# A change to a kernel

A Trainium2 kernel in raw Bass. Each change is traced through the code before it is run; then its result is given, and at the end why.

## The inputs

From the reference program:

~~~python
D_MODEL = 1024
BATCH = 1
SEQ = 512
DEPTH = 1
N_META = 16
EPS = 1e-6
DA_HEADS = 4
DA_HEAD_DIM = 64
DA_V_DIM = 2 * DA_HEAD_DIM
DA_WIDTH = DA_HEADS * DA_V_DIM
ROPE_THETA = 500000.0
ROPE_DIM = DA_HEAD_DIM // 4
Q_BLOCK = 128
GLA_HEADS = 4
GLA_DK = 64
GLA_DV = 128
GLA_WIDTH = GLA_HEADS * GLA_DV
GLA_GATE_RANK = 16
GLA_TAU = 16.0
GLA_CHUNK = 64
MIX_WIDTH = DA_WIDTH + GLA_WIDTH
IN_SIZES = (DA_HEADS * 2 * DA_HEAD_DIM, DA_HEADS * 2 * DA_HEAD_DIM, DA_WIDTH, GLA_HEADS * GLA_DK, GLA_HEADS * GLA_DK, GLA_WIDTH, GLA_WIDTH, GLA_GATE_RANK, GLA_GATE_RANK)
IN_WIDTH = sum(IN_SIZES)
PEER_HEADS = 8
PEER_NKEYS = 128
PEER_EXPERTS = PEER_NKEYS * PEER_NKEYS
PEER_KEY_DIM = 128
PEER_TOPK = 16
PEER_BLOCK = 256
POOL_WINDOWS = (2, 4, 8, 16)
POOL_GROUPS = len(POOL_WINDOWS)
POOL_WIDTH = D_MODEL
POOL_GROUP = POOL_WIDTH // POOL_GROUPS
SGU_CHUNK = 128
SGU_WIDTH = D_MODEL
SGU_HEADS = 8
SGU_HEAD_DIM = SGU_WIDTH // SGU_HEADS
N_BRANCHES = 2
D_FF = 2816
CONV_WIDTH = 3
def setup_inputs(seed=0):
    out = dict(first_inputs(seed))
    for name, value in second_inputs(seed + 1).items():
        if name != "x":
            out[name + "_2"] = value
    return out
def setup_inputs(seed=0):
    import zlib
    import numpy as np
    out = dict(_drawn_inputs(seed))
    spreads = {}
    factors = {'da_subln_w': 9.078,
     'gla_gate_b_f': 2.71,
     'gla_gate_b_b': 2.886,
     'gla_norm_w': 12.014,
     'final_norm_w': 7.257,
     'pool_scale_2': 8.485,
     'sgu_norm_2': 30.489,
     'b_spatial_2': 10.177,
     'conv_b_2': 4.41,
     'ple_norm_2': 200.0,
     'ln2_w': 12.604,
     'ffn_norm_2': 3.987}
    for name, (base, spread) in spreads.items():
        noise = np.random.default_rng([zlib.crc32(name.encode()), seed]).standard_normal(out[name].shape)
        drawn = base * np.exp(spread * noise) if base else spread * noise
        out[name] = jnp.asarray(drawn.astype(out[name].dtype))
    for name, factor in factors.items():
        out[name] = (out[name] * factor).astype(out[name].dtype)
    return out
~~~

## The kernel

This version passes the check below. Parts that the changes do not touch are left out, as marked.

~~~python
from contextlib import ExitStack
import concourse.bass as bass
import numpy as np
from concourse import mybir
P = 128
D = 1024
KC = D // P
T = 512
TT = T // P
M = 16
TM = T + M
HEADS = 4
# ... lines 13 to 17 left out
PH = 8
TOP = 16
NK = 128
# ... lines 21 to 28 left out
SLOTS = 4
# ... lines 30 to 32 left out
N_U = 48
N_POOL = N_U + NK
N_WP = N_POOL + 8
# ... lines 36 to 51 left out
    _at += _n
NVEC = _at
XL = 4
GRP = 4
GROUPS = NK // GRP
# ... lines 57 to 62 stand in the diff
TURN = 2 + WEAVE
WOVEN = WEAVE * PH
GAP = 4
TILES_AT = WOVEN + 2 * GAP
TILE_U = OCT * 5 // 8
TAIL_AT = TILES_AT + GT * TILE_U
SPILLED = NK - GRP
LOW_POOL = N_PQ + SLOTS - 1
TURN_BANKS = (2, 3, 0)
ROWS = 8
ROWS_G = 4
PICKS = PH * TOP
TURN_PICKS = 15
# ... lines 76 to 82 stand in the diff
        return k % ROWS
    return (k - HEAD_PICKS) % ROWS_G if k < PICKS else (k - PICKS) % ROWS
def row_before(k):
    return max((x for x in range(k) if row_buffer(x) == row_buffer(k)), default=-1)
def row_use(k):
    return row_buffer(k), sum(row_buffer(x) == row_buffer(k) for x in range(k))
assert HEAD_PICKS + GT * TILE_PICKS + TAIL_PICKS == PICKS and PICKS % ROWS == 0
def build(nc, io, out):
# ... lines 91 to 93 left out
    with ctx:
        def sem(name):
            return ctx.enter_context(nc.semaphore(name))
        WORDS = 53200
        arena = ctx.enter_context(nc.sbuf_tensor("arena", [P, WORDS], f32))
        psum = ctx.enter_context(nc.psum_tensor("psum", [P, 8 * 512], f32))
        class Region:
            def __init__(self, start):
                self.at = self.top = start
            def take(self, n, dt=f32):
                words = n if dt in (f32, u32, i32) else (n + 1) // 2
                v = arena[:, self.at:self.at + words]
                self.at += words
                assert self.at <= WORDS, self.at
                return v if dt is f32 else v.bitcast(dt)
        def v3(ap, a):
            return ap.rearrange("p (a b) -> p a b", a=a)
# ... lines 111 to 127 left out
        ring = base.at
        wraw = v3(base.take(SLOTS * D), SLOTS)
        wh = v3(base.take(SLOTS * D, f16), SLOTS)
        wl = v3(base.take(SLOTS * D, f16), SLOTS)
        ring_end, x_parts = base.at, base.at
        xsq = v3(arena[:, base.at:base.at + KC * T], KC)
# ... lines 134 to 136 left out
        FREE = base.at
        r = Region(FREE)
# ... lines 139 to 141 left out
        gtmp = v3(arena[:, r.at:r.at + 5 * T], 5)
        pr = v3(r.take(4 * TM), 4)
        pa = v3(r.take(2 * TM), 2)
        wz_at = Region(r.at)
# ... lines 146 to 154 left out
        z32 = Region(r.at).take(TM)
        gT = v3(arena[:, r.at:r.at + 5 * T], 5)
        otmp = v3(r.take(4 * T), 4)
        first_end = r.at
        r = Region(FREE)
# ... lines 160 to 162 left out
        assert r.at <= FREE + HEADS * (T + TM)
        r = Region(ring)
        kt8, qt8 = (r.take((NLEV - 1) * T) for _ in range(2))
        assert r.at <= ring_end
        KT, QT = ([v[:, i * T:(i + 1) * T] for i in range(NLEV - 1)] + [rtmp[:, j, :]]
                  for j, v in enumerate((kt8, qt8)))
        E = v3(Region(x_parts + HEADS * TM // 2).take(2 * T), 2)
# ... lines 170 to 181 left out
        r = Region(FREE)
# ... lines 183 to 187 left out
        nstd = r.take(P)
        ninv = r.take(P)
        r = Region(FREE)
        idx_tok = v3(r.take(3 * T), 3)
        idxT = v3(r.take(3 * T), 3)
# ... lines 193 to 200 stand in the diff
        r = Region(region_v)
        hots = lambda: [r.take(OCT * P, f16).rearrange("p (g j n) -> p g j n", g=OCT // QUAD, n=QUAD) for _ in range(2)]
        hot_row, hot_slab, hot_high, hot_low = (hots() for _ in range(4))
        assert r.at <= region_g
        r = Region(region_g)
        G = [v3(r.take(P * NT), P) for _ in range(2)]
        act_p = v3(r.take(4 * ND), 4)
        own_tok = psum[:, 6 * 512:8 * 512]
        own_sum = [r.take(D) for _ in range(2)]
        own_at, own_gate, own_dot, own_coef = r.take(PICKS, u32), r.take(PICKS), r.take(PICKS), r.take(PICKS)
        own_rows = v3(r.take(ROWS_G * D), ROWS_G)
        assert r.at <= WORDS
# ... lines 213 to 229 left out
        assert r.at >= region_g + P * NT
        more_rows = v3(r.take((ROWS - ROWS_G) * D), ROWS - ROWS_G)
        assert r.at <= region_g + 2 * P * NT
        assert r.at <= WORDS
        r = Region(region_g)
        vh = v3(r.take(GRP * D, f16), GRP)
        vl = v3(r.take(GRP * D, f16), GRP)
        Ah = v3(r.take(GRP * ND, f16), GRP)
        Al = v3(r.take(GRP * ND, f16), GRP)
        act_s = v3(r.take(GRP * ND), GRP)
        at_s = v3(r.take(2 * ND), 2)
        assert r.at <= region_g + P * NT
        r = Region(FREE)
# ... lines 243 to 246 left out
        t2 = r.at
# ... lines 248 to 250 left out
        wsT = r.take(D)
        bsp = r.take(D)
        mt = r.at
        win.append([r.take(T + 16) for _ in range(2)])
        mtmp = v3(arena[:, mt:mt + 2 * T], 2)
        assert r.at <= WORDS - 5300
        r = Region(FREE)
        ggh, ggl = v3(r.take(FC * T, f16), FC), v3(r.take(FC * T, f16), FC)
        upb = [r.take(T + 2) for _ in range(4)]
        cv = v3(r.take(6 * T), 6)
        prw = v3(r.take(2 * T), 2)
        pth, ptl = v3(r.take(2 * T, f16), 2), v3(r.take(2 * T, f16), 2)
        assert r.at <= WORDS - 5300
        r = Region(FREE)
# ... lines 265 to 272 stand in the diff
        high_cut, low_cut, slab_done = sem("high_cut"), sem("low_cut"), sem("slab_done")
        vslab_in = [sem(f"vslab_in{i}") for i in range(SLOTS)]
        vhigh_cut, vlow_cut = sem("vhigh_cut"), sem("vlow_cut")
        slab_read = sem("slab_read")
        wz_cut = sem("wz_cut")
# ... lines 278 to 284 stand in the diff
                self.eng, self.s, self.n, self.off = eng, s, 0, 0
            def link(self, ins):
                ins.then_inc(self.s, 1)
                self.n += 1
                self.eng.wait_ge(self.s, self.off + self.n)
            def enter(self, off):
                self.off, self.first = off, self.n
            def leave(self, per, times):
                assert self.n - self.first == per, (self.n - self.first, per)
                self.n, self.off = self.first + per * times, 0
# ... lines 295 to 303 left out
        class Norm:
# ... lines 305 to 320 left out
            def act(self, act, meanwhile=lambda: None):
                act.wait_ge(ss_done, self.i + 1)
                nc.scalar.activation(self.std, bank(self.b, TM if self.meta else P), ACT.Sqrt, bias=EPSC,
                                     scale=1.0 / D).then_inc(std_done, 1)
# ... lines 325 to 330 left out
            def sum(self, pe, c):
                first = c == 0
                if self.pooled is not None and c < FIRST:
# ... lines 334 to 336 left out
                    c, first = 0, True
# ... lines 338 to 343 left out
                else:
                    for t in range(TT):
                        last = nc.tensor.matmul(bank(self.b, P), strip[:, 96 - 32 * t:96 - 32 * t + P],
                                                self.sq[:, c, t * P:(t + 1) * P], start=first and t == 0,
# ... lines 348 to 350 left out
            def add_squares(self, pool):
                for c in range(1, FIRST):
# ... lines 353 to 355 left out
                    nc.gpsimd.tensor_tensor(self.sq[:, 0, 0:T], self.sq[:, 0, 0:T], self.sq[:, c, 0:T],
                                            ALU.add).then_inc(squares_added, 1)
# ... lines 358 to 401 left out
        def cut_high(act, g, s):
            act.wait_ge(slab_in[s], g * 16 + 16)
            wait(act, slab_done, g * SLOTS + (s + 1 - SLOTS))
            nc.scalar.activation(wh[:, s, :], wraw[:, s, :], ACT.Copy, scale=WS).then_inc(high_cut, 1)
        def cut_high_scaled(act, g, s):
            act.wait_ge(slab_in[s], g * 16 + 16)
            wait(act, slab_done, g * SLOTS + (s + 1 - SLOTS))
# ... lines 409 to 421 left out
            def upto(self, n):
                while self.n <= min(n, N_END - 1):
                    self.cut(self.eng, self.n // SLOTS, slot(self.n))
                    self.n += 1
# ... lines 426 to 432 left out
        def chunk_pair(pe, n, banks, norm):
            for i in range(2):
                pe.wait_ge(low_cut, n + i + 1)
            for c in range(KC):
                norm.wait_cut(pe, c)
                for i in range(2):
                    last = parts(banks[i], *wslab(slot(n + i), c), xh[:, c, 0:T], xl[:, c, 0:T], c == 0, c == KC - 1)
                    if c == KC - 1:
                        last.then_inc(slab_done, 1)
# ... lines 442 to 447 left out
        def chunk(pe, n, sl, ps, sh=None, slo=None, kc=KC, meta=None, norm=None, half=None, cols=T):
# ... lines 449 to 458 left out
            if half != 0:
                last.then_inc(slab_done, 1)
# ... lines 461 to 497 left out
        hot_slab_out, hot_out, g_done, g_out = sem("hot_slab_out"), sem("hot_out"), sem("g_done"), sem("g_out")
        def sel4(side):
            return sel[:, side, :].rearrange("p (t k a) -> p t k a", t=TT, k=TOP)
        act_stored = [sem(f"act_stored{i}") for i in range(4)]
        act_in = [sem(f"act_in{i}") for i in range(GRP)]
        g_stored, g_in = [sem(f"g_stored{i}") for i in range(2)], [sem(f"g_in{i}") for i in range(2)]
        gelu_out, gated_out, a_cut, expert_done, acc_out = (sem("gelu_out"), sem("gated_out"), sem("a_cut"),
                                                       sem("expert_done"), sem("acc_out"))
        own_turned, own_acted = sem("own_turned"), sem("own_acted")
        own_in = [sem(f"own_in{i}") for i in range(ROWS)]
        own_dotted, own_added = sem("own_dotted"), sem("own_added")
# ... lines 509 to 524 left out
        def pairs(x, odd):
            at = T if odd else P
            return A_at[x].rearrange("p (a b) -> p a b", a=2)[:, :, at:at + P]
# ... lines 528 to 549 left out
        def _(sp):
            sp.dma_start(X[:, :, T:TM], io["metaT"]).then_inc(meta_in, 16)
            for i in range(XL):
                c = slice(i * KC // XL, (i + 1) * KC // XL)
                sp.dma_start(X[:, c, 0:T], io["xT"][:, c, :]).then_inc(x_in[i], 16)
                if i == 0:
                    sp.dma_start(ones, io["ones"]).then_inc(ones_in, 16)
            sp.dma_start(vec, io["vec"]).then_inc(vecs_in, 16)
            for s in range(SLOTS):
                sp.dma_start(wraw[:, s, :], io["w"][s]).then_inc(slab_in[s], 16)
            for dst, name in ((ident, "ident"), (iota, "iota"), (perm, "perm"), (masks, "masks"), (ropec, "ropec"),
                              (ropes, "ropes"), (icnt, "icnt"), (io16, "io16"), (w2[0:DH], "w2"), (wz, "wz"), (strip, "strip"),
                              (steps, "steps"), (strip8, "strip8")):
                sp.dma_start(dst, io[name]).then_inc(consts_in, 16)
            def slabs(lo, hi):
                with sp.Fori(lo // SLOTS, hi // SLOTS) as g:
                    for s in range(SLOTS):
                        sp.wait_ge(low_cut, g * SLOTS + (s + 1 - SLOTS))
                        sp.dma_start(wraw[:, s, :], io["w"][bass.ds(g * SLOTS + s, 1)].rearrange(
                            "a p n -> p (a n)")).then_inc(slab_in[s], 16)
            slabs(SLOTS, N_WO)
            sp.wait_ge(wide_done, HEADS)
            slabs(N_WO, N_PQ + SLOTS)
            sp.wait_ge(res_out, KC)
            sp.dma_start(keysT, io["keysT"]).then_inc(keys_in, 16)
            slabs(N_PQ + SLOTS, N_U + TAIL_AT // SLOTS * SLOTS + 2 * SLOTS)
            sp.wait_ge(g_done, GT * OCT * 2)
            for s in range(SLOTS):
# ... lines 578 to 611 stand in the diff
            sp.dma_start(bsp, io["bsp"].partition_broadcast(P)).then_inc(small_in, 16)
            slabs(N_POOL + SLOTS, N_UP + SLOTS)
            sp.wait_ge(res2_out, KC)
            sp.dma_start(prw, io["pT"]).then_inc(p_in, 16)
            slabs(N_UP + SLOTS, N_END)
            for c in range(KC):
                sp.wait_ge(y_out, c + 1)
                sp.dma_start(out[:, c, :], yout[:, c, :]).then_inc(stored, 16)
            sp.wait_ge(stored, 16 * KC)
        @block.tensor
        def _(pe):
# ... lines 623 to 651 left out
            for part in range(2):
# ... lines 653 to 656 left out
                for g in range(4):
# ... lines 658 to 669 left out
                    last.then_inc(slab_done, 1)
# ... lines 671 to 706 left out
            def turn_over(turn):
                par = turn % 2
# ... lines 709 to 715 left out
                nc.tensor.transpose(psum[0:M, 6 * 512 + par * P:6 * 512 + (par + 1) * P],
                                    pa[:, par, T:TM], ident).then_inc(turn_done, 1)
# ... lines 718 to 883 left out
            def expert_input(e, n, s, b, half=None):
                wait(pe, gelu_out, e - 1)
# ... lines 886 to 919 left out
            def gate_octet(e, b):
                pe.wait_ge(hot_out, e + 1)
                for half in range(2):
                    wait(pe, g_out, e * 2 + (half - 3))
# ... lines 924 to 942 left out
            def expert_output(n, s, first=False, last=False):
                pe.wait_ge(vlow_cut, n + 1)
                pe.wait_ge(a_cut, n + 1)
                if last:
                    pe.wait_ge(own_added, PICKS + 1)
                for c in range(KC):
                    cols = slice(c * P, (c + 1) * P)
                    ins = parts(bank(c, ND), vh[:, s, cols], vl[:, s, cols], Ah[:, s, :], Al[:, s, :], first, last)
                    if last:
                        nc.tensor.transpose(bank(c, P, ND), own_sum[0][:, cols], ident).then_inc(own_turned, 1)
                if not last:
                    ins.then_inc(expert_done, 1)
            pe.wait_ge(g_out, ND // 4)
            pe.wait_ge(gelu_out, NK)
            pe.wait_ge(own_dotted, PICKS)
# ... lines 958 to 974 left out
            for n in range(N_POOL, N_WP):
                wait(pe, zpool_out, n - N_POOL - 3)
# ... lines 977 to 981 left out
            for n in range(N_WP, N_SV):
# ... lines 983 to 991 left out
                last.then_inc(slab_done, 1)
            for half in range(2):
                if half == 1:
                    pe.wait_ge(y_cut, KC)
                for g in range(4):
# ... lines 997 to 1004 left out
                    last.then_inc(slab_done, 1)
# ... lines 1006 to 1060 left out
            def down(f, s, first=False, last=False):
# ... lines 1062 to 1066 left out
                ins.then_inc(slab_done, 1)
# ... lines 1068 to 1080 left out
            for c in range(KC):
# ... lines 1082 to 1090 left out
                last.then_inc(slab_done if c % 4 == 3 else ple_done, 1)
# ... lines 1092 to 1106 left out
        def _(act):
# ... lines 1108 to 1120 left out
            for n in range(N_Q, N_V):
                cuts.upto(n + 3)
                act.wait_ge(slab_done, n + 1)
# ... lines 1124 to 1130 left out
            for part in range(2):
                cuts.upto(N_V + 4 * part + 7)
                act.wait_ge(slab_done, N_V + 4 * part + 4)
# ... lines 1134 to 1139 left out
            for n in range(N_GQ, N_GR):
                cuts.upto(n + 3)
                act.wait_ge(slab_done, n + 1)
# ... lines 1143 to 1181 left out
            for n in range(N_GR, N_WO):
                act.wait_ge(slab_done, n + 1)
                nc.scalar.activation(sgr[:, n - N_GR, :], bank(n % 4), ACT.Sigmoid, scale=ISW).then_inc(sig_out, 1)
            def turn_copy(turn):
                par, t = turn % 2, turn % TT
# ... lines 1187 to 1296 left out
            def query_out(m, n, side):
                act.wait_ge(slab_done, n + 1)
# ... lines 1299 to 1307 left out
            def store_early(e, x, buf=act_p):
                act.wait_ge(gelu_out, e + 1)
                act.dma_start(early[bass.ds(e, 1)].rearrange("a p n -> p (a n)"),
                              buf[:, x, :]).then_inc(act_stored[x], 16)
            def early_gelu(e, n, x, b, k, buf=act_p, before=act_p):
                if 0 < e <= SPILLED:
                    store_early(e - 1, (x - 1) % 4, before)
                act.wait_ge(slab_done, n + 1)
                if e < NK:
                    wait(act, act_stored[x], k * 16)
                nc.scalar.activation(buf[:, x, :], bank(b, ND), ACT.Gelu, scale=ISW).then_inc(gelu_out, 1)
            cuts.cut = cut_high_scaled
            for h in range(PH):
# ... lines 1321 to 1326 left out
                for j in range(WEAVE):
                    e = WEAVE * h + j
                    cuts.upto(n + 2 + j + 3)
                    if j < 2:
# ... lines 1331 to 1337 stand in the diff
                    gate_exp(PH - 1)
                spilled(e)
            for v, b in enumerate(TURN_BANKS):
                act.wait_ge(idx_turned, v + 1)
# ... lines 1342 to 1345 left out
            def tile_turn(t):
                par, e = t % 2, TILES_AT + t * TILE_U
                wait(act, g_stored[par], t // 2 * 16)
                for i in range(OCT):
                    cuts.upto(N_U + e + (i + i // 4 + (i % 4 == 3)) // 2 + 3)
                    for half in range(2):
                        act.wait_ge(g_done, t * (2 * OCT) + (2 * i + half + 1))
                        lo = i * OCT + 4 * half
                        nc.scalar.activation(G[par][:, :, lo:lo + 4],
                                             v3(bank(2 * (i % 2) + half), 4).rearrange("p n i -> p i n"),
                                             ACT.Copy).then_inc(g_out, 1)
                    h = i + i // 4
# ... lines 1358 to 1364 stand in the diff
                act.wait_ge(vslab_in[s], g * 16 + 16)
                wait(act, expert_done, g * GRP + (s + 1 - GRP))
                nc.scalar.activation(vh[:, s, :], vraw[:, s, :], ACT.Copy, scale=WS).then_inc(vhigh_cut, 1)
            def gated_high(g, s):
                act.wait_ge(gated_out, g * GRP + (s + 1))
                nc.scalar.activation(Ah[:, s, :], at_s[:, s % 2, :], ACT.Copy).then_inc(a_high, 1)
            def value_group(g, last=False):
                for s in range(GRP):
                    if s < GRP - 1:
                        value_high(g, s + 1)
                    elif not last:
# ... lines 1376 to 1382 stand in the diff
                if e == TAIL_AT + 5:
# ... lines 1384 to 1390 stand in the diff
                if s == GRP - 1:
                    value_high(1, 0)
                gated_high(0, s)
# ... lines 1394 to 1399 stand in the diff
                n3.square(c)
            n3.act(act)
            for c in range(KC):
                act.wait_ge(final1_out, c + 1)
# ... lines 1404 to 1407 left out
            for n in range(N_POOL, N_WP):
                c = n - N_POOL
                cuts.upto(n + 3)
                act.wait_ge(slab_done, n + 1)
# ... lines 1412 to 1414 left out
            for n in range(N_WP, N_SV):
                cuts.upto(n + 3)
                for c in (2 * (n - N_WP), 2 * (n - N_WP) + 1):
                    if c % 2 == 0:
                        act.wait_ge(slab_done, n + 1)
# ... lines 1420 to 1424 left out
            for half in range(2):
                cuts.upto(N_SV + 4 * half + 7)
                act.wait_ge(slab_done, N_SV + 4 * half + 4)
# ... lines 1428 to 1435 left out
            nc.scalar.activation(vrs[:, 0:TT], vss[:, 0:TT], ACT.Sqrt, bias=EPSC,
                                 scale=1.0 / D).then_inc(vstd_out, 1)
            for n in range(N_SU, N_GA):
                cuts.upto(n + 3)
                act.wait_ge(slab_done, n + 1)
                nc.scalar.activation(U2[:, n - N_SU, :], bank(4 + n % 2), ACT.Gelu, scale=ISW).then_inc(u_out, 1)
            act.wait_ge(sgu_cut, KC)
            for n in range(N_GA, N_WO2):
# ... lines 1444 to 1446 left out
                if i % 2 == 0:
                    act.wait_ge(slab_done, n + 1)
# ... lines 1449 to 1458 left out
            def up_turn(i):
                for pair in range(2):
                    for side in range(2):
                        s = 2 * pair + side
                        cuts.ahead(i + N_UP // SLOTS, s)
                        act.wait_ge(slab_done, i * SLOTS + (N_UP + s + 1))
# ... lines 1465 to 1471 left out
            with act.Fori(1, FC // 2) as i:
# ... lines 1473 to 1486 left out
            def product_out(c):
                if c % 4 == 3:
                    act.wait_ge(slab_done, N_PP + c // 4 + 1)
# ... lines 1490 to 1500 left out
            for n in range(N_PG, N_END):
# ... lines 1502 to 1506 left out
                act.wait_ge(slab_done, n + 1)
# ... lines 1508 to 1514 left out
        def _(dve):
# ... lines 1516 to 1582 left out
            def difference(turn):
                par = turn % 2
# ... lines 1585 to 1592 left out
                nc.vector.scalar_tensor_tensor(out=pa[:, par, :], in0=pr[:, 2 * par, :],
                                               scalar=rz_[:, 0:1], in1=pr[:, 2 * par + 1, :],
                                               op0=ALU.mult, op1=ALU.add).then_inc(diff_done, 1)
# ... lines 1596 to 1645 left out
            for n in range(N_WO, N_PQ):
                cuts.upto(n + 3)
                dve.wait_ge(slab_done, n + 1)
                c = n - N_WO
                nc.vector.scalar_tensor_tensor(out=X[:, c, 0:T], in0=bank(4 + n % 4), scalar=ISW,
                                               in1=X[:, c, 0:T], op0=ALU.mult,
                                               op1=ALU.add).then_inc(res_out, 1)
# ... lines 1653 to 1662 left out
            def choose(head, sc, own):
# ... lines 1664 to 1677 left out
                settled(nc.vector.tensor_tensor(c4, tiles(ts[:, 0, :]).unsqueeze(3).to_broadcast(full),
                                                    tiles(ts[:, 1, :]).unsqueeze(2).to_broadcast(full), ALU.add))
# ... lines 1680 to 1706 left out
                settled(nc.vector.tensor_reduce(gsum[:, 0:TT], g3, AX.X, ALU.add))
# ... lines 1708 to 1711 left out
                for side in range(2):
                    last = nc.vector.tensor_reduce(tiles(idx_tok[:, side, :])[:, :, cols], sel4(side), AX.X, ALU.add)
                settled(last)
                at = slice(head * TOP, (head + 1) * TOP)
                in_tok = slice(ND + head * TOP, ND + (head + 1) * TOP)
                nc.vector.tensor_copy(own_gate[:, at], idx_tok[:, 2, in_tok])
                nc.vector.scalar_tensor_tensor(out=own_at[:, at], in0=idx_tok[:, 0, in_tok], scalar=float(NK),
                                               in1=idx_tok[:, 1, in_tok], op0=ALU.mult,
                                               op1=ALU.add).then_inc(head_done, 1)
            LOWEST = -3.0e38
            def own_dots(lo, n):
                dve.wait_ge(own_turned, 1)
                for k in range(lo, lo + n):
                    b, use = row_use(k)
                    x = own_row(b)
                    dve.wait_ge(own_in[b], use * 16 + 16)
                    nc.vector.tensor_tensor_reduce(out=x, in0=x, in1=own_tok, scale=1.0, scalar=0.0, op0=ALU.mult,
# ... lines 1729 to 1735 stand in the diff
                    dve.wait_ge(own_added, k - 1)
                    ins = nc.vector.scalar_tensor_tensor(out=to, in0=x, scalar=by, in1=to, op0=ALU.mult, op1=ALU.add)
                ins.then_inc(own_added, 1)
            for h in range(PH):
                third = TURN_PICKS // 3
# ... lines 1741 to 1750 left out
            def one_hots(e):
                b = e % 2
                full = [P, OCT // QUAD, P, QUAD]
                col = lambda v: v3(v[:, e * OCT:(e + 1) * OCT], OCT // QUAD).unsqueeze(2).to_broadcast(full)
# ... lines 1755 to 1761 left out
            def tile_turn(t):
                e = TILES_AT + t * TILE_U
                picks = HEAD_PICKS + t * TILE_PICKS
                for i in range(OCT):
                    one_hots(t * OCT + i)
                    if t == 0 and i == 1:
                        dve.wait_ge(low_cut, cuts.n)
                    if i:
                        cuts.upto(N_U + e + (i - 1 + (i - 1) // 4 + ((i - 1) % 4 == 3)) // 2 + 3)
                    elif t:
                        cuts.upto(N_U + e - 1 + 3)
                    if i in TILE_DOTS:
# ... lines 1774 to 1790 stand in the diff
                                        ALU.subtract).then_inc(a_cut, 1)
            def value_low(g, s):
# ... lines 1793 to 1808 stand in the diff
                    dve.wait_ge(own_acted, 1)
# ... lines 1810 to 1833 stand in the diff
                                               op0=ALU.mult, op1=ALU.add).then_inc(acc_out, 1)
            Norm("final1", 0).dve(dve, dst=X, done=final1_out)
            Norm("mixn", 7).dve(dve)
            nc.vector.tensor_scalar(PSC, vec[:, VEC["pscale"]:VEC["pscale"] + KC], ISW, None,
# ... lines 1838 to 1841 left out
            for n in range(N_POOL, N_WP):
                c = n - N_POOL
# ... lines 1844 to 1866 left out
            for n in range(N_SU, N_GA):
# ... lines 1868 to 1872 left out
                nc.vector.scalar_tensor_tensor(
                    out=v3(m, TT), in0=v3(bank(6 + h % 2), TT), scalar=col,
                    in1=bsp[:, h * P:(h + 1) * P].unsqueeze(1).to_broadcast([P, TT, P]), op0=ALU.mult,
                    op1=ALU.add).then_inc(mix_read, 1)
# ... lines 1877 to 1880 left out
            for n in range(N_GA, N_WO2):
# ... lines 1882 to 1884 left out
                if i % 2:
                    dve.wait_ge(slab_done, n + 1)
# ... lines 1887 to 1890 left out
                    if b >= KC:
                        dve.wait_ge(branch_out, b + 1)
                        dchain.link(nc.vector.tensor_tensor(V2[:, c, :], V2[:, c, :], mtmp[:, b % 2, :], ALU.add))
                        cut_onto(V2[:, c, :], yh[:, c, :], yl[:, c, :], m_cut)
            for n in range(N_WO2, N_UP):
                cuts.upto(n + 3)
                dve.wait_ge(slab_done, n + 1)
                c = n - N_WO2
                nc.vector.scalar_tensor_tensor(out=X[:, c, 0:T], in0=bank(n % 4), scalar=ISW,
                                               in1=X[:, c, 0:T], op0=ALU.mult,
                                               op1=ALU.add).then_inc(res2_out, 1)
            Norm("ffnn", 7).dve(dve)
            def conv(i, f, pair, side):
                s = 2 * pair + side
                dst = cv[:, 3 * pair + side, :]
                cw = lambda tap: vec[:, bass.ds(f + (VEC["convw"] + tap * 2 * FC + side * FC), 1)]
                cb = vec[:, bass.ds(f + (VEC["convb"] + side * FC), 1)]
# ... lines 1908 to 1911 left out
                return nc.vector.scalar_tensor_tensor(out=dst, in0=upb[s][:, 0:T], scalar=cw(0), in1=dst,
                                                      op0=ALU.mult, op1=ALU.add)
            def up_turn(i):
                for pair in range(2):
# ... lines 1916 to 1925 left out
                    fi = bass.ds(f, 1)
                    flat = lambda x: x[:, fi, :].rearrange("p a n -> p (a n)")
                    cut_onto(p_, flat(ggh), flat(ggl), ffn_cut)
            first = dchain.n
            up_turn(0)
            per = dchain.n - first
            with dve.Fori(1, FC // 2) as i:
# ... lines 1933 to 1937 left out
            with dve.Fori(1, FC // SLOTS) as i:
# ... lines 1939 to 1944 left out
            dve.wait_ge(slab_done, N_PP)
            for c in range(KC):
                nc.vector.scalar_tensor_tensor(out=X[:, c, 0:T], in0=bank(c), scalar=ISW,
                                               in1=X[:, c, 0:T], op0=ALU.mult,
                                               op1=ALU.add).then_inc(down_out, 1)
            cuts.upto(N_PG + 1)
            Norm("plen", 0).dve(dve)
            for n in range(N_PG, N_END):
# ... lines 1953 to 1957 left out
                nc.vector.tensor_tensor(X[:, c, 0:T], X[:, c, 0:T], ptmp[:, c % 2, :],
                                        ALU.add).then_inc(ple_out, 1)
            Norm("final2", 0).dve(dve, dst=yout, done=y_out)
        @block.gpsimd
        def _(pool):
            nc.gpsimd.memset(EPSC, EPS).then_inc(pool_step, 1)
            nc.gpsimd.memset(z32[0:DH], 1.0).then_inc(pool_step, 1)
            pool.wait_ge(slab_done, N_WO)
# ... lines 1966 to 1983 left out
            def own_fetch(k):
                b, before = row_buffer(k), row_before(k)
                if before >= PICKS:
                    pool.wait_ge(own_added, before - PICKS + 1)
# ... lines 1988 to 1997 stand in the diff
                    n = LOW_POOL + h * TURN + j
                    cut_low_scaled(pool, n // SLOTS, slot(n))
                    if 0 < h < PH - 1:
                        if j == 0 and h == 1:
# ... lines 2002 to 2007 left out
                    elif h == PH - 1 and j >= TURN - ROWS_G:
                        k = HEAD_PICKS + j - (TURN - ROWS_G)
# ... lines 2010 to 2012 left out
            for k in range(HEAD_PICKS + ROWS_G, 2 * PICKS):
# ... lines 2014 to 2017 left out
            for c in range(KC):
# ... lines 2019 to 2024 left out
                for kk in range(c // 2 + 1):
# ... lines 2026 to 2029 left out
                    nc.gpsimd.tensor_tensor(dst[:, lo:16 + T], src[:, lo:16 + T], src[:, lo - w:16 + T - w],
                                            ALU.add).then_inc(window_out, 1)
# ... lines 2032 to 2041 left out
def tables():
# ... lines 2043 to 2059 left out
    for n, s in enumerate(SMALL):
        first = i // (2 * s) * (2 * s) + s - 1
        before = (i[:, None] > i[None]) & (i[:, None] <= first[None])
        behind = (i[:, None] > first[None]) & (i[:, None] <= i[None])
# ... lines 2064 to 2110 left out
    for at, half, side, z in ((0, 0, "f", zf), (32, 1, "b", zb)):
# ... lines 2112 to 2124 left out
def kernel(**inputs):
# ... lines 2126 to 2129 left out
    io = {n: nc.dram_tensor(f"in_{n}", v.shape, mybir.dt.from_np(v.dtype), kind="ExternalInput").ap()
# ... lines 2131 to 2136 left out
~~~

## The check

Each version is built for the chip and then run in the instruction-level simulator with its race detector on. The run must end, and the outputs must be finite and agree with the reference within bounds. A version can fail by a data race, a semaphore race, a deadlock, NaN or inf, wrong values, a read of memory that it has not written, or a refusal by the build. The simulator fills memory that was never written with NaN and refuses most reads of bytes that still belong to an earlier tile.

## Change 1, to the kernel above

~~~diff
--- before.py
+++ after.py
@@ -57,6 +57,7 @@
 NT = 64
 ND = T - P
 GT = ND // NT
+GD = GT - 1
 OCT = 8
 QUAD = 2
 WEAVE = 10
@@ -76,7 +77,7 @@
 HEAD_PICKS = (PH - 2) * TURN_PICKS
 TILE_DOTS = (0, 2, 4, 5, 6)
 TAIL_PICKS = 8
-LEAD = 8
+LEAD = GRP
 TILE_PICKS = len(TILE_DOTS)
 def row_buffer(k):
     if k < HEAD_PICKS:
@@ -193,8 +194,8 @@
         tok16 = v3(idx_tok.rearrange("p a b -> p (a b)")[:, 0:2 * T].bitcast(f16), 4)
         slab16, row16, gateh, gatel = (tok16[:, v, :] for v in range(4))
         iota16 = v3(idx_tok[:, 2, 0:QUAD * P // 2].bitcast(f16), P)
-        GB = [v3(arena[:, FREE + i * GT * GRP * NT:FREE + (i + 1) * GT * GRP * NT], GT) for i in (1, 0)]
-        assert 2 * GT * GRP * NT <= 6 * T
+        GB = [v3(arena[:, FREE + i * GD * GRP * NT:FREE + (i + 1) * GD * GRP * NT], GD) for i in (1, 0)]
+        assert 2 * GD * GRP * NT <= 6 * T
         region_v = r.at
         vraw = v3(r.take(SLOTS * D), SLOTS)
         region_g = r.at
@@ -265,8 +266,11 @@
         pgs = v3(r.take(KC * T), KC)
         yout = v3(r.take(KC * T), KC)
         ptmp = v3(r.take(2 * T), 2)
-        def own_row(b):
-            return own_rows[:, b, :] if b < ROWS_G else more_rows[:, b - ROWS_G, :]
+        v_rows = v3(arena[:, x_parts:x_parts + (ROWS - ROWS_G) * D], ROWS - ROWS_G)
+        def own_row(b, out=False):
+            if b < ROWS_G:
+                return own_rows[:, b, :]
+            return (v_rows if out else more_rows)[:, b - ROWS_G, :]
         consts_in, vecs_in, ones_in, meta_in = sem("consts_in"), sem("vecs_in"), sem("ones_in"), sem("meta_in")
         x_in = [sem(f"x_in{i}") for i in range(XL)]
         slab_in = [sem(f"slab_in{i}") for i in range(SLOTS)]
@@ -278,7 +282,7 @@
         dve_step, act_step, pool_step = sem("dve_step"), sem("act_step"), sem("pool_step")
         def slot(n):
             return n % SLOTS
-        gmat = nc.dram_tensor("gate_matrix", [GT, P, NK * NT], f32, kind="Internal").ap()
+        gmat = nc.dram_tensor("gate_matrix", [GD, P, NK * NT], f32, kind="Internal").ap()
         early = nc.dram_tensor("early_activations", [SPILLED, P, ND], f32, kind="Internal").ap()
         class Chain:
             def __init__(self, eng, s):
@@ -578,34 +582,34 @@
                 n = N_U + TAIL_AT // SLOTS * SLOTS + 2 * SLOTS + s
                 sp.wait_ge(low_cut, n + 1 - SLOTS)
                 sp.dma_start(wraw[:, s, :], io["w"][n]).then_inc(slab_in[s], 16)
-                if s:
-                    sp.dma_start(vraw[:, s - 1, :], io["v"][s - 1]).then_inc(vslab_in[s - 1], 16)
-            sp.dma_start(vraw[:, GRP - 1, :], io["v"][GRP - 1]).then_inc(vslab_in[GRP - 1], 16)
-            for s in g_stored:
-                sp.wait_ge(s, GT // 2 * 16)
-            def load_group(g, par, first=False, acts=True):
+            for s in range(GRP):
+                sp.dma_start(vraw[:, s, :], io["v"][NK - GRP + s]).then_inc(vslab_in[s], 16)
+            sp.wait_ge(g_stored[0], (GD + 1) // 2 * 16)
+            sp.wait_ge(g_stored[1], GD // 2 * 16)
+            def load_group(g, par, first=False):
                 wait(sp, gated_out, (g - 1) * GRP)
-                sp.dma_start(GB[par], gmat[:, :, bass.ds(g * (GRP * NT), GRP * NT)].rearrange(
+                at = NK - GRP if first else (g - 1) * GRP
+                sp.dma_start(GB[par], gmat[:, :, bass.ds(at * NT, GRP * NT)].rearrange(
                     "t p n -> p t n")).then_inc(g_in[par], 16)
+                if first:
+                    return
                 for s in range(GRP):
-                    if not first:
-                        sp.wait_ge(vlow_cut, g * GRP + (s + 1 - GRP))
-                        sp.dma_start(vraw[:, s, :], io["v"][bass.ds(g * GRP + s, 1)].rearrange(
-                            "a p n -> p (a n)")).then_inc(vslab_in[s], 16)
-                    if acts:
-                        if not first:
-                            sp.wait_ge(gated_out, g * GRP + (s + 1 - GRP))
-                        sp.wait_ge(act_stored[s], g * 16 + 16)
-                        sp.dma_start(act_s[:, s, :], early[bass.ds(g * GRP + s, 1)].rearrange(
-                            "a p n -> p (a n)")).then_inc(act_in[s], 16)
+                    sp.wait_ge(vlow_cut, g * GRP + (s + 1 - GRP))
+                    sp.dma_start(vraw[:, s, :], io["v"][bass.ds(at + s, 1)].rearrange(
+                        "a p n -> p (a n)")).then_inc(vslab_in[s], 16)
+                    if not isinstance(g, int) or g > 1:
+                        sp.wait_ge(gated_out, g * GRP + (s + 1 - GRP))
+                    sp.wait_ge(act_stored[s], (g - 1) * 16 + 16)
+                    sp.dma_start(act_s[:, s, :], early[bass.ds(at + s, 1)].rearrange(
+                        "a p n -> p (a n)")).then_inc(act_in[s], 16)
             load_group(0, 0, first=True)
+            load_group(1, 1)
+            with sp.Fori(0, GROUPS // 2 - 2) as o:
+                load_group(o * 2 + 2, 0)
+                load_group(o * 2 + 3, 1)
+            load_group(GROUPS - 2, 0)
             slabs(N_POOL, N_POOL + SLOTS)
-            load_group(1, 1)
-            with sp.Fori(1, GROUPS // 2 - 1) as o:
-                load_group(o * 2, 0)
-                load_group(o * 2 + 1, 1)
-            load_group(GROUPS - 2, 0)
-            load_group(GROUPS - 1, 1, acts=False)
+            load_group(GROUPS - 1, 1)
             sp.wait_ge(acc_out, KC)
             sp.wait_ge(final1_out, KC)
             sp.dma_start(wsT, io["wsT"]).then_inc(small_in, 16)
@@ -1331,7 +1335,7 @@
                         scores_out(m + j, h, h % 2, j)
                     early_gelu(e, n + 2 + j, e % 4, 4 + e % 2, e // 4)
             def spilled(e):
-                cuts.upto(N_U + e + 3)
+                cuts.upto(min(N_U + e + 3, N_POOL - 1))
                 early_gelu(e, N_U + e, e % 4, 4 + e % 2, e // 4)
             for e in range(WOVEN, WOVEN + GAP):
                 if e == WOVEN:
@@ -1358,7 +1362,8 @@
                     if h % 2 or i % 4 == 3:
                         spilled(e + h // 2)
                 act.wait_ge(g_out, t * (2 * OCT) + 2 * OCT)
-                act.dma_start(gmat[t], G[par].rearrange("p i n -> p (i n)")).then_inc(g_stored[par], 16)
+                if t < GD:
+                    act.dma_start(gmat[t], G[par].rearrange("p i n -> p (i n)")).then_inc(g_stored[par], 16)
             for t in range(GT):
                 tile_turn(t)
             def value_high(g, s):
@@ -1376,7 +1381,7 @@
                         value_high(g + 1, 0)
                     gated_high(g, s)
             for e in range(TAIL_AT, NK):
-                cuts.upto(N_U + e + 3)
+                cuts.upto(min(N_U + e + 3, N_POOL - 1))
                 if e == NK - 1:
                     gated_high(0, 0)
                 spilled(e)
@@ -1384,7 +1389,7 @@
                     act.wait_ge(own_dotted, PICKS)
                     nc.scalar.activation(own_coef, own_dot, ACT.Gelu).then_inc(own_acted, 1)
                 if e == NK - GRP - 1:
-                    act.wait_ge(g_stored[0], GT // 2 * 16)
+                    act.wait_ge(g_stored[0], (GD + 1) // 2 * 16)
                 if NK - GRP - 1 <= e < NK - 1:
                     value_high(0, e - (NK - GRP - 1))
             for s in range(1, GRP):
@@ -1394,6 +1399,7 @@
             with act.Fori(1, GROUPS - 1) as g:
                 value_group(g)
             value_group(GROUPS - 1, last=True)
+            cuts.upto(N_POOL + 2)
             n3, n4 = Norm("final1", 0), Norm("mixn", 7)
             for c in range(KC):
                 act.wait_ge(acc_out, c + 1)
@@ -1729,7 +1735,7 @@
                                                    op1=ALU.add, accum_out=own_dot[:, k:k + 1]).then_inc(own_dotted, 1)
             def own_add(k, b, turn):
                 dve.wait_ge(own_in[b], turn * 16 + (row_use(PICKS + b)[1] * 16 + 16))
-                x, to, by = own_row(b), own_sum[b % 2], own_coef[:, bass.ds(k, 1)]
+                x, to, by = own_row(b, True), own_sum[b % 2], own_coef[:, bass.ds(k, 1)]
                 if isinstance(k, int) and k < 2:
                     ins = nc.vector.tensor_scalar(to, x, by, None, ALU.mult)
                 else:
@@ -1774,17 +1780,22 @@
                         own_dots(picks + TILE_DOTS.index(i), 1)
             for t in range(GT):
                 tile_turn(t)
-            def gated(g, par, s, acts=act_s):
+            def gated(g, par, s):
+                first = isinstance(g, int) and g == 0
                 if s == 0:
                     dve.wait_ge(g_in[par], (g // 2) * 16 + 16 if isinstance(g, int) else g * 8 + (16 - 8 * par))
-                if acts is act_s:
-                    dve.wait_ge(act_in[s], g * 16 + 16)
+                if first:
+                    dve.wait_ge(gelu_out, SPILLED + s + 1)
                 else:
-                    dve.wait_ge(gelu_out, SPILLED + s + 1)
-                tl = lambda ap: v3(ap, GT)
+                    dve.wait_ge(act_in[s], g * 16)
+                acts, at, dense = (act_p if first else act_s)[:, s, :], at_s[:, s % 2, :], GD * NT
+                slab = NK - GRP + s if first else (g - 1) * GRP + s
                 wait(dve, a_cut, g * GRP + (s - 1))
-                nc.vector.tensor_tensor(tl(at_s[:, s % 2, :]), tl(acts[:, s, :]),
-                                        GB[par][:, :, s * NT:(s + 1) * NT], ALU.mult).then_inc(gated_out, 1)
+                nc.vector.tensor_tensor(v3(at[:, 0:dense], GD), v3(acts[:, 0:dense], GD),
+                                        GB[par][:, :, s * NT:(s + 1) * NT], ALU.mult)
+                nc.vector.tensor_tensor(at[:, dense:ND], acts[:, dense:ND],
+                                        G[GD % 2][:, bass.ds(slab, 1), :].rearrange("p a i -> p (a i)"),
+                                        ALU.mult).then_inc(gated_out, 1)
             def gated_low(g, s):
                 dve.wait_ge(a_high, g * GRP + (s + 1))
                 nc.vector.tensor_tensor(Al[:, s, :], at_s[:, s % 2, :], Ah[:, s, :],
@@ -1793,16 +1804,15 @@
                 dve.wait_ge(vhigh_cut, g * GRP + (s + 1))
                 nc.vector.scalar_tensor_tensor(out=vl[:, s, :], in0=vraw[:, s, :], scalar=WS, in1=vh[:, s, :],
                                                op0=ALU.mult, op1=ALU.subtract).then_inc(vlow_cut, 1)
-            def value_group(g, par, turn=None, acts=act_s):
+            def value_group(g, par, turn):
                 for s in range(GRP):
                     value_low(g, s)
-                    gated(g, par, s, acts)
-                    if turn is not None:
-                        own_add(g * GRP + (s + LEAD), par * GRP + s, turn)
+                    gated(g, par, s)
+                    own_add(g * GRP + s, par * GRP + s, turn)
                     gated_low(g, s)
             for e in range(TAIL_AT, NK):
                 i = e - TAIL_AT
-                cuts.upto(N_U + e + 3)
+                cuts.upto(min(N_U + e + 3, N_POOL - 1))
                 if i < 4:
                     own_dots(PICKS - TAIL_PICKS + 2 * i, 2)
                 if i == 6:
@@ -1810,24 +1820,31 @@
                     dchain.link(nc.vector.scalar_tensor_tensor(out=own_coef, in0=own_coef, scalar=WS, in1=own_gate,
                                                                op0=ALU.mult, op1=ALU.mult))
                 if i >= 7:
-                    for pick in ((0, 1), (2, 3, 4), (5, 6, 7))[i - 7]:
+                    for pick in ((0,), (1,), (2, 3))[i - 7]:
                         own_add(pick, pick, 0)
                 if e >= NK - 3:
                     value_low(0, e - (NK - 3))
+            dve.wait_ge(g_stored[0], (GD + 1) // 2 * 16)
+            dve.wait_ge(g_out, GT * OCT * 2)
             for s in range(GRP):
                 if s == GRP - 1:
                     value_low(0, s)
                 gated(0, 0, s)
-                own_add(s + LEAD, (s + LEAD) % ROWS, (s + LEAD) // ROWS)
                 gated_low(0, s)
-            with dve.Fori(0, (GROUPS - 1) // 2 - 1) as o:
-                value_group(o * 2 + 1, 1, o + 1)
-                value_group(o * 2 + 2, 0, o + 2)
-            value_group(GROUPS - 3, 1, GROUPS // 2 - 1)
-            dve.wait_ge(own_added, PICKS)
-            nc.vector.tensor_tensor(own_sum[0], own_sum[0], own_sum[1], ALU.add).then_inc(own_added, 1)
-            value_group(GROUPS - 2, 0)
-            value_group(GROUPS - 1, 1, acts=act_p)
+            with dve.Fori(0, GROUPS // 2 - 1) as o:
+                value_group(o * 2 + 1, 1, o)
+                value_group(o * 2 + 2, 0, o + 1)
+            for s in range(GRP):
+                value_low(GROUPS - 1, s)
+                gated(GROUPS - 1, 1, s)
+                if s < 2:
+                    for pick in range(PICKS - GRP + 2 * s, PICKS - GRP + 2 * s + 2):
+                        own_add(pick, pick % ROWS, pick // ROWS)
+                if s == 2:
+                    dve.wait_ge(own_added, PICKS)
+                    nc.vector.tensor_tensor(own_sum[0], own_sum[0], own_sum[1], ALU.add).then_inc(own_added, 1)
+                gated_low(GROUPS - 1, s)
+            cuts.upto(N_POOL + 2)
             for c in range(KC):
                 dve.wait_ge(own_turned, c + 2)
                 nc.vector.scalar_tensor_tensor(out=X[:, c, 0:T], in0=bank(c), scalar=ISW, in1=X[:, c, 0:T],
@@ -1988,10 +2005,10 @@
                 elif before >= 0:
                     pool.wait_ge(own_dotted, before + 1)
                 if k == PICKS + ROWS_G:
-                    pool.wait_ge(g_stored[1], GT // 2 * 16)
+                    pool.wait_ge(slab_done, N_POOL)
                 table = io["urows"] if k < PICKS else io["v"].rearrange("a p n -> (a p) n")
                 nc.gpsimd.indirect_dma_start(
-                    own_row(b), None, table,
+                    own_row(b, k >= PICKS), None, table,
                     bass.IndirectOffsetOnAxis(own_at[:, k % PICKS:k % PICKS + 1], 0)).then_inc(own_in[b], 16)
             for h in range(PH + 1):
                 for j in range(TURN if h < PH else 2 * GAP):
~~~

### Trace

1. Hunks in order.
 - `GD = GT - 1` is 5, with GT = 384/64 = 6. `LEAD = GRP`.
 - `GB` shrinks to 5 tiles, and `gmat` to `[GD, ...]`.
 - `v_rows` at `x_parts` holds the output-side rows 4 to 7; `own_row` gains `out`.
 - sp: v loads, `g_stored` waits, `load_group`, and the place of `slabs(N_POOL, ...)`.
 - act: cut cap at `N_POOL - 1`, tile 5 not stored, `g_stored[0]` count, a late `cuts.upto(N_POOL + 2)`.
 - dve: `own_add` source, `gated` as two instructions, new pick schedule, new waits, late cuts.
 - pool: a `slab_done` wait, and the destination of gathers with k >= PICKS.

2. Constants: WOVEN = 80, TILES_AT = 88, TILE_U = 5, TAIL_AT = 118, SPILLED = 124, GROUPS = 32, N_POOL = 176. Group 0 now handles slabs 124..127, and group g >= 1 handles slabs 4(g-1)..4(g-1)+3.

3. Does every operand of one step name the same slab?
 - Group 0: v is `io["v"][NK - GRP + s]`, the gate columns start at 124*64, and `act_p[:, s, :]` holds e = 124+s because e % 4 = s. `slab = NK - GRP + s` agrees.
 - Group 1: `at` = 0 for v, gates and `early`, and `slab` = s.
 - Group 31: `at` = 120 and `slab` = 120+s. Slabs 0..127 are covered once, and the sum over n does not depend on slab order.

4. Shapes. `GB` is two blocks of 5*4*64 = 1280 words, 2560 <= 3072, each `[P, 5, 256]`. `at[:, 0:320]` splits as 5x64. `G[par]` is `[P, 128, 64]`, and `G[par][:, :, lo:lo + 4]` fills slab by token, so `G[1][:, ds(slab, 1), :]` flattened is `[P, 64]`, matching tokens 320..383. Tile 5 has par 1, and GD % 2 = 1. All operands are SBUF fp32.

5. Is G[1] intact until the last `gated`? Act writes it at t = 5 after `g_stored[1]` >= 32 (tiles 1 and 3). vh, vl, Ah, Al, act_s and at_s total 2048+2048+768+768+1536+768 = 7936 words, inside G[0]'s 8192. `more_rows` does lie in G[1], but `own_row(b, k >= PICKS)` sends all late gathers in buffers 4 to 7 to `v_rows`. Gathers with k < 128 that use buffers 4 to 7 have k < HEAD_PICKS = 90. DVE reads G[1] after `g_out` >= 96 = GT*OCT*2.

6. Is G[0] stored before it is overwritten? Tiles 0, 2 and 4 give three stores, 48 = `(GD + 1) // 2 * 16`. Act waits for it at e = 123 before `value_high(0, 0)`. `value_low` in the tail precedes DVE's own wait, but it waits on `vhigh_cut`, which act raises only after that point. at_s comes after the new DVE wait, and act_s after sp's.

7. sp no longer waits for a tile 5 store. Does the GB load strike idx_tok, still read for one-hots? sp passed `sp.wait_ge(g_done, GT * OCT * 2)` earlier: all gate matmuls are done, and `gate_octet` waits `hot_out`. The one-hots were therefore complete, and that line also covers vraw over the hots.

8. v_rows: x_parts..+4096 words, the extent of xsq, which belongs to the split activations. Is PE still reading there? The gather k = 132 follows `pool.wait_ge(slab_done, N_POOL)`. That count needs slab 175, and matmuls finish in program order. The next visible writer is `n3.square(c)`, behind acc_out, own_turned and `own_added` = PICKS+1, so after every `own_add`. The exact allocation lines there are left out.

9. Picks. Tail i = 7, 8, 9 adds 0, 1, 2 and 3, buffers 0 to 3, whose gathers precede pool's new wait. Loop o = 0: group 1 adds 4..7, buffers 4..7, turn 0; group 2 adds 8..11, buffers 0..3, turn 1. At o = 14, group 30 adds 120..123, turn 15. The last group adds 124..127 with turn 15, then sums at s = 2 after `own_added` >= 128. Total 4+120+4 = 128. Pool reuses a row only after `own_added` reaches `before - PICKS + 1`.

10. Load counts. Group g's act_s is the g-th load, and DVE waits `act_in[s]` >= 16g. `early` slab 4(g-1)+s is store number g of its semaphore, and sp waits (g-1)*16+16 = 16g; g = 31 gives 496, slabs 120..123. Overwriting act_s waits `gated_out` >= 4g+s-3, the previous group's use; group 1 has no earlier use. `g_in`: g = 1 waits 16, g = 2 waits 32, g = 31 waits 256, all matching. sp's loop gives groups 2..29, then 30 and 31.

11. Deadlock at the turn. Act at e = 123 needs v slab 124. Act at e = 127 needs `gated_out` >= 1 before its last gelu. DVE's first `gated` needs only gelu 125, already done, and GB[0], from stores already issued. DVE's tail needs vhigh for s = 0..2, which act does by e = 125. `gated(0, 0, 3)` needs gelu 128, issued right after `gated_high(0, 0)`. `value_high(1, 0)` needs `vlow_cut` 1 through sp and expert_done 1; both follow from DVE's s = 0. Pool's wait on slab 175 blocks only pick 4 onward, used in group 1. The chain ends.

12. Late cuts. sp loads slabs 176..179 on `low_cut` 173..176, satisfied once slab 175 is cut; the cap keeps act and dve from asking earlier. Both then cut 176..178 before the norms, and DVE waits for nothing act has yet to pass.

13. `gated`'s first instruction has no increment. Can act read at[0:320] early? The increment is on the next VectorE instruction; the Trainium skill's page on PSUM calls VectorE's queue strict FIFO and has increments fire on completion. The at_s reuse is held by `wait(dve, a_cut, g * GRP + (s - 1))` before both halves, and GB reload by `gated_out` from the second.

14. Weighing. Riskiest is v_rows over the split activations, closed by `pool.wait_ge(slab_done, N_POOL)`; next, the resident G[1], closed by the `out` flag and `dve.wait_ge(g_out, ...)`. Indices, counts and the turn between phases agree. What remains is the left-out layout and the increment-free half of `gated`. The forecast is a pass.

Verdict before the run: it passes the check (chance of passing: 83 in 100).

### Result

The version passed the check. It also gave the right result on a Trainium2 chip.

## Why change 1 passed

A near version deadlocked:

~~~text
DeadlockException: Deadlock detected!
simulate(): machine quiescent with 12 timeline(s) still parked — deadlock:
  Core 0: ACT waits for SP, SP waits for DVE, DVE waits for ACT.
  The program has branches, so an instruction said to be still to come may never run.
  Core 0: ACT is stuck at I-13083 (EventSemaphore, just before kernel.py:409): slab_in0 (Sem108) is 704 and must be >= 720. SP I-444 (DMACopy, kernel.py:572) would add 16, but comes 78 instructions after I-232, where SP is stuck; 2 more instructions would add to it.
[cut]
~~~

From that version to this one:

~~~diff
--- before.py
+++ after.py
@@ -1336,5 +1336,5 @@
                     early_gelu(e, n + 2 + j, e % 4, 4 + e % 2, e // 4)
             def spilled(e):
-                cuts.upto(N_U + e + 3)
+                cuts.upto(min(N_U + e + 3, N_POOL - 1))
                 early_gelu(e, N_U + e, e % 4, 4 + e % 2, e // 4)
             for e in range(WOVEN, WOVEN + GAP):
@@ -1382,5 +1382,5 @@
                     gated_high(g, s)
             for e in range(TAIL_AT, NK):
-                cuts.upto(N_U + e + 3)
+                cuts.upto(min(N_U + e + 3, N_POOL - 1))
                 if e == NK - 1:
                     gated_high(0, 0)
@@ -1400,4 +1400,5 @@
                 value_group(g)
             value_group(GROUPS - 1, last=True)
+            cuts.upto(N_POOL + 2)
             n3, n4 = Norm("final1", 0), Norm("mixn", 7)
             for c in range(KC):
@@ -1812,5 +1813,5 @@
             for e in range(TAIL_AT, NK):
                 i = e - TAIL_AT
-                cuts.upto(N_U + e + 3)
+                cuts.upto(min(N_U + e + 3, N_POOL - 1))
                 if i < 4:
                     own_dots(PICKS - TAIL_PICKS + 2 * i, 2)
@@ -1844,4 +1845,5 @@
                     nc.vector.tensor_tensor(own_sum[0], own_sum[0], own_sum[1], ALU.add).then_inc(own_added, 1)
                 gated_low(GROUPS - 1, s)
+            cuts.upto(N_POOL + 2)
             for c in range(KC):
                 dve.wait_ge(own_turned, c + 2)
~~~

The riskiest place is the hand-over to the pool slabs. This change moves `slabs(N_POOL, N_POOL + SLOTS)` behind `load_group(GROUPS - 2, 0)`, so slab 176 is loaded only after nearly all value groups. `min(N_U + e + 3, N_POOL - 1)` stops the cuts in `spilled` and in both tail loops at slab 175. `cuts.upto(N_POOL + 2)` takes 176 to 178 after the last group.

The near version lacked the cap. At e = 125, 48 + 125 + 3 = 176, and ACT's cut waits for `slab_in[0]` at 44 * 16 + 16 = 720. The message shows ACT there, with 704 present and the missing 16 due from a DMA 78 instructions beyond SP's position.

The printed part of the message does not show the other two waits. SP likely stands in `load_group(1, 1)` at `sp.wait_ge(vlow_cut, ...)`, value 1. DVE likely stands at its own cut of slab 176, which comes before `value_low(0, 0)` at e = 125.

The rule comes from the code and the message: a wait must not come before the work that its DMA's issuing queue waits for. With the cap, DVE reaches `value_low(0, 0)`, SP goes on, and `low_cut` 173 to 176 is already met when SP reaches slabs 176 to 179.

The trace in hindsight. The forecast was right. Step 12 decided it: it found that SP's loads of 176 to 179 need only `low_cut` 173 to 176, and that the cap keeps both engines from asking earlier. Step 11 supports it with the order of the tail. 

Step 8 rested on left-out layout lines for other users of the `x_parts` area, and step 12 on the left-out body of the low cut. The pass shows no fault there in the checker, and the right result on the chip agrees with it. The same holds for step 13, the first multiply in `gated` that carries no increment.

To carry over. When a load moves later in a queue's program, find every look-ahead that waits for it, compute the first trip whose index reaches the moved load, and check that no work needed by the queue's earlier waits stands behind that look-ahead.
